# A change to a kernel

A Trainium2 kernel in raw Bass for eight cores. Each change is traced through the code before it is run; then its result is given, and at the end why.

## The inputs

From the reference program:

~~~python
D_MODEL = 1024
BATCH = 8
SEQ = 2048
DEPTH = 2
DEC_BATCH = 128
DEC_SEQ = 8
PAST_LEN = 16384
PAGE_SIZE = 128
SSD_HEAD_DIM = 64
SSD_INNER = D_MODEL
SSD_HEADS = SSD_INNER // SSD_HEAD_DIM
SSD_GROUPS = 4
SSD_STATE = 128
SSD_CONV = 4
SSD_CHUNK = 128
D_XBC = SSD_INNER + 2 * SSD_GROUPS * SSD_STATE
D_SC = D_MODEL
SC_CONV = 3
D_FF = 2816
N_MOD = 9
EPS = 1e-6
D_PROJ = SSD_INNER + D_XBC + SSD_HEADS + 3 * D_SC + 2 * D_MODEL
kernel_name = "hybrid_ssd_shortconv_adaln_decoder_step"
def setup_inputs(seed: int = 0) -> dict:
    key = jax.random.key(seed)
    ks = iter(jax.random.split(key, 40))
    nrm = lambda shape, s: jax.random.normal(next(ks), shape, jnp.float32) * s
    gain = lambda shape: 1.0 + nrm(shape, 0.02)
    dt0 = jnp.exp(jax.random.uniform(next(ks), (DEPTH, SSD_HEADS), jnp.float32,
                                     np.log(1e-3), np.log(1e-1)))
    a0 = jax.random.uniform(next(ks), (DEPTH, SSD_HEADS), jnp.float32, 1.0, 16.0)
    return {
        "x_prompt": nrm((BATCH, SEQ, D_MODEL), 1.0),
        "x_sample": nrm((DEC_BATCH, DEC_SEQ, D_MODEL), 1.0),
        "c_prompt": nrm((BATCH, D_MODEL), 1.0),
        "c_sample": nrm((DEC_BATCH, D_MODEL), 1.0),
        "state_ssm": nrm((DEPTH, DEC_BATCH, SSD_HEADS, SSD_HEAD_DIM, SSD_STATE), 0.3),
        "state_conv_ssd": nrm((DEPTH, DEC_BATCH, SSD_CONV - 1, D_XBC), 1.0),
        "state_conv_short": nrm((DEPTH, DEC_BATCH, SC_CONV - 1, D_SC), 1.0),
        "w_ada": nrm((DEPTH, D_MODEL, N_MOD * D_MODEL), 0.5 * D_MODEL ** -0.5),
        "b_ada": nrm((DEPTH, N_MOD * D_MODEL), 0.02),
        "norm_ffn1": gain((DEPTH, D_MODEL)),
        "norm_mix": gain((DEPTH, D_MODEL)),
        "norm_ffn2": gain((DEPTH, D_MODEL)),
        "ffn1_w_gu": nrm((DEPTH, D_MODEL, 2 * D_FF), D_MODEL ** -0.5),
        "ffn1_w_down": nrm((DEPTH, D_FF, D_MODEL), D_FF ** -0.5),
        "ffn2_w_gu": nrm((DEPTH, D_MODEL, 2 * D_FF), D_MODEL ** -0.5),
        "ffn2_w_down": nrm((DEPTH, D_FF, D_MODEL), D_FF ** -0.5),
        "w_in": nrm((DEPTH, D_MODEL, D_PROJ), D_MODEL ** -0.5),
        "ssd_conv_w": nrm((DEPTH, SSD_CONV, D_XBC), SSD_CONV ** -0.5),
        "ssd_conv_b": nrm((DEPTH, D_XBC), 0.02),
        "ssd_dt_bias": dt0 + jnp.log(-jnp.expm1(-dt0)),
        "ssd_a_log": jnp.log(a0),
        "ssd_d": gain((DEPTH, SSD_HEADS)),
        "ssd_norm": gain((DEPTH, SSD_INNER)),
        "w_out_ssd": nrm((DEPTH, SSD_INNER, D_MODEL), SSD_INNER ** -0.5),
        "sc_conv_w": nrm((DEPTH, SC_CONV, D_SC), SC_CONV ** -0.5),
        "w_out_sc": nrm((DEPTH, D_SC, D_MODEL), D_SC ** -0.5),
        "w_o": nrm((DEPTH, D_MODEL, D_MODEL), D_MODEL ** -0.5),
        "norm_final": gain((D_MODEL,)),
    }
~~~

## The kernel

This version passes the check below. Parts that the changes do not touch are left out, as marked.

~~~python
import numpy as np
from contextlib import ExitStack
import concourse.bass as bass
import concourse.mybir as mybir
from concourse.bass_utils import run_bass_kernel_spmd
F32 = mybir.dt.float32
BF16 = mybir.dt.bfloat16
AF = mybir.ActivationFunctionType
ALU = mybir.AluOpType
NCORES = 8
D = 1024
DFF = 2816
NJ = DFF // 128
LP = 2048
NS = 16
# ... lines 16 to 19 left out
WB = 256
NSLOT = 5
# ... lines 22 to 24 left out
B_OSSD, B_OSC, B_WO, NMIXB = NWIN, NWIN + 4, NWIN + 8, NWIN + 12
SMP = 4
NT = [512, 512, 512, 512, 128]
# ... lines 28 to 53 left out
    def then_inc(self, sig, *names, by=1):
        sig.count += by
        for n in names:
            if self.eng.e is None:
                assert n not in sig.at, n
                sig.at[n] = sig.count
            else:
                assert sig.at[n] == sig.count, n
        if self.ins is not None:
            self.ins.then_inc(sig.h, by)
class Eng:
# ... lines 65 to 67 left out
    def wait_ge(self, sig, name):
        if self.e is None:
            return
        v = sig.count if name is PREV else sig.at[name]
        if v > self.seen.get(sig, 0):
            self.seen[sig] = v
            self.e.wait_ge(sig.h, v)
    def matmul(self, out, lhsT, rhs, start, stop):
        return Ins(self, self.e and self.e.matmul(out, lhsT=lhsT, rhs=rhs, start=start, stop=stop))
# ... lines 77 to 94 left out
    def dma(self, out, in_):
        return Ins(self, self.e and self.e.dma_start(out=out, in_=in_))
class Arena:
# ... lines 98 to 102 left out
    def alloc(self, name, shape, dtype, at=None):
# ... lines 104 to 106 left out
        if at is None:
            at = (self.off + 63) // 64 * 64
            self.off = at + size
        assert at % 32 == 0 and at + size <= self.end, (name, at + size)
# ... lines 111 to 116 stand in the diff
    def __init__(self):
        self.ring = []
# ... lines 119 to 128 left out
    def ffn(self, l, which, tiles, lead, late, mods):
# ... lines 130 to 132 left out
        while jb < NBLK:
            n = lead if jb == 0 and lead else 1
# ... lines 135 to 141 stand in the diff
                self.npair += 1
            if mods and n == 1:
                items.append(self.mod(*mods.pop(0)))
            jb += n
        order = [(m, si) for m in range(8 - late) for si in range(len(tiles))]
        order += [(m, si) for si in range(len(tiles)) for m in range(8 - late, 8)]
# ... lines 148 to 159 left out
    def mixer(self, l, nmods):
        table, n = {}, 0
        for k in range(4):
# ... lines 163 to 166 left out
            base += [("wo", m) for m in range(8)]
            blocks, uses = {}, {}
            for s, (kind, m) in enumerate(base):
                out = []
# ... lines 171 to 177 stand in the diff
                blk = first[kind] // WB + m // 2 if kind in first else {"osc": B_OSC, "ossd": B_OSSD, "wo": B_WO}[kind] + m // 2
                if m % 2 == 0 and kind not in ("gsc", "osc", "gssd", "ossd"):
                    blocks[kind] = self.block("mix", l, blk)
                elif m % 2 == 0 and kind in ("gsc", "gssd"):
                    blocks[kind] = self.block("mix", l, blk)
# ... lines 183 to 195 left out
            for blk, (kk, s, nn) in uses.items():
                if blk is not None:
                    table[kk, s] = [t + (True,) if t[0] == nn else t for t in table[kk, s]]
# ... lines 199 to 205 stand in the diff
    at, pace = (SMP_CHUNK_AT, 1.0) if c == SMP else CHUNK_AT[c]
    return at + int(r * pace + 0.5)
def chunks_at(k, s):
    return [(c, r) for c in list(range(4)) + ([SMP] if k == 0 else []) for r in range(16) if step_slot(c, r) == s]
def seqs_at(k, s):
    return [(b, s - t) for b, t in SEQ_AT[k] if 0 <= s - t < 6]
CAST_GRP = ((C_XBC // WB, 8), (C_Z // WB, 4), (C_SCB // WB, 12), (C_GSC // WB, 4), (B_OSC, 4), (C_GSSD // WB, 4), (B_OSSD, 4), (B_WO, 4))
def cast_grp(b):
    for g, (lo, n) in enumerate(CAST_GRP):
# ... lines 215 to 218 left out
def build_program():
# ... lines 220 to 223 left out
        return nc.dram_tensor(name, list(shape), F32, kind="ExternalInput").ap()
    def dout(name, shape):
        return nc.dram_tensor(name, list(shape), F32, kind="ExternalOutput").ap()
    def dscr(name, shape, dt):
        return nc.dram_tensor(name, list(shape), dt, kind="Internal").ap()
# ... lines 229 to 234 left out
    s0A_in = din("s0A_in", [2, NS, 1024, 128])
# ... lines 236 to 256 left out
    ssm_s_out = dout("ssm_s_out", [2, NS, 1024, 128])
# ... lines 258 to 265 left out
    def pb(b, n=512, off=0):
        return psum[:, b * 512 + off:b * 512 + off + n]
# ... lines 268 to 282 left out
    ones_b = A.alloc("ones_b", [128, 128], BF16)
# ... lines 284 to 296 left out
    n_sq = A.alloc("n_sq", [128, 512], BF16)
    h_tmp = A.alloc("h_tmp", [128, 256], F32)
    n_tmp = [A.alloc(f"n_tmp{i}", [128, 512], F32) for i in range(2)]
    n_rstd = A.alloc("n_rstd", [128, 512], F32)
    PQ = (A.off + 63) // 64 * 64
    REG = {}
    for ri, r in enumerate("PQ"):
        b0 = PQ + 18432 * ri
        REG[r] = [A.alloc(f"{r}0", [128, 8, 512], BF16, at=b0), A.alloc(f"{r}1", [128, 8, 512], BF16, at=b0 + 8192),
                  A.alloc(f"{r}S", [128, 8, 128], BF16, at=b0 + 16384)]
# ... lines 307 to 341 left out
    EXT = []
    for l in range(2):
        b0 = XB + (32768 if l == 0 else 0)
        EXT.append(dict(m1=A.alloc(f"m1_{l}", [128, 8, 512], BF16, at=b0),
# ... lines 346 to 350 left out
                        s0A=[A.alloc(f"s0A{i}_{l}", [128, 8, 128], F32, at=b0 + at) for i, at in enumerate((20480, 24576, 16384))],
# ... lines 352 to 363 left out
    pe_done, act_done, dve_done, pool_done = (sem(n) for n in ("pe_done", "act_done", "dve_done", "pool_done"))
    tab_in, cst_in, wdt_in = sem("tab_in"), sem("cst_in"), sem("wdt_in")
    x_in = [sem(f"x_in{k}") for k in range(5)]
    x_st = [sem(f"x_st{k}") for k in range(4)]
# ... lines 368 to 375 left out
    s0A_ld = [sem(f"s0A_ld{i}") for i in range(3)]
    s0T_ld = [sem(f"s0T_ld{i}") for i in range(3)]
    s0A_st = [sem(f"s0A_st{i}") for i in range(3)]
# ... lines 379 to 383 left out
    FF, MX, NG = {}, {}, {}
    FF[0, 0, 0] = plan.ffn(0, 0, SA, 2, 0, left)
    FF[0, 0, 1] = plan.ffn(0, 0, SB2, 0, 3, [])
    MX[0], NG[0] = plan.mixer(0, list(range(24, 32)))
# ... lines 388 to 392 left out
    MX[1], NG[1] = plan.mixer(1, [])
# ... lines 394 to 400 left out
    def grp_index(l, k, kind, m, q):
        for s in range(88):
            for n, kd, mm_, qq, blk, frees in MX[l][k, s]:
                if (kd, mm_, qq) == (kind, m, q):
                    return n
    def rb_index(l, k, c, half):
        at = 8 * k + 2 * c + half if c != SMP else 8 + half
# ... lines 408 to 417 stand in the diff
            table.setdefault(lo + t * (hi - lo) // n, []).append((jobs[t // 21], t % 21))
    def put(J, slots, table):
        for r, s in enumerate(slots):
            table.setdefault(s, []).append((J, r))
    last = None
    for l in range(2):
# ... lines 424 to 436 stand in the diff
        lay([j0, j1], 14 if l == 0 else 2, 84, t)
        t = JOBS[l, 0, 1] = {}
        jS = job(l, 1, SMP, "f1", l, RP, 2, 6, ("nm", (l, 0, 1), 7))
        lay([jS], 4, 40, t)
        j0 = job(l, 1, 0, "f1", l, RP, 0, 6, ("h", (l, 1, SMP), 7))
        put(j0, [46, 48, 50, 52, 54, 55, 56, 57, 57, 57, 58, 58] + [58] * 4 + [59] * 5, t)
        for k in range(4):
# ... lines 444 to 449 left out
            if k == 3:
                t.clear()
                put(J, [64, 64, 65, 65, 66, 66, 67, 67, 68, 68, 69, 70] + [71, 71, 72, 72, 73, 74, 75, 76, 77], t)
                j3 = job(l, 2, 3, "mx", l, RQ, 1, 6, ("nm", (l, 2, 2), 7))
# ... lines 454 to 457 left out
        jS = job(l, 2, SMP, "mx", l, RQ, 2, 6, ("nm", (l, 2, 3), 7))
# ... lines 459 to 463 left out
        if l == 0:
# ... lines 465 to 467 left out
            last = ("h", (1, 0, SMP), 7)
# ... lines 469 to 476 left out
    def x_wait(e, J, kc):
        l, i, k, st, sl = J["l"], J["i"], J["k"], J["st"], J["sl"]
# ... lines 479 to 486 left out
        elif k in (0, 1):
# ... lines 488 to 498 left out
    def slot_wait(pe, idx):
        if ring[idx][0] == "mix":
            pe.wait_ge(w_copy[idx % NSLOT], ("ld", idx))
        else:
            pe.wait_ge(w_cast[idx % NSLOT], ("ld", idx))
    def free_by(kind, q):
        if kind in ("dt", "z", "c", "gsc", "gssd") or (kind == "xbc" and q == SMP):
            return act_done
        return dve_done
    CHAIN = [(0, c) for c in range(4)] + [(0, SMP)] + [(k, c) for k in range(1, 4) for c in range(4)]
    def chunk(l, k, c):
        RP, RQ = regs(l)
        samp = c == SMP
        cols = slice(0, 128) if samp else slice(128 * c, 128 * c + 128)
        xcA, xcB, X = REG[RQ][0], REG[RQ][1], EXT[l]
        def src(m):
            if samp:
                return X["xbcs"][:, m, :]
            return (xcA[:, m, cols] if m < 8 else xcB[:, m - 8, cols])
        pq = c % 2 if not samp else 0
        tk = tok_s if samp else tok[:, c]
        def cp(g):
            if samp:
                return Cp_s[:, 4 * g:4 * g + 4, :]
            return Cp[g // 2][:, 4 * (g % 2):4 * (g % 2) + 4, :]
        i = CHAIN.index((k, c))
        before = (l,) + CHAIN[i - 1] if i else None
        two = [j for j in CHAIN[:i] if (j[1] % 2 if j[1] != SMP else 0) == pq]
        return dict(id=(l, k, c), l=l, k=k, samp=samp, cols=cols, src=src, xdt=xdt[pq], tok=tk, B=Btok_s if samp else Btok,
                    xd=xdtd_s if samp else xdtd, cp=cp, state=not samp and (k, c) != (0, 0), before=before, xfree=(l,) + two[-1] if two else None,
                    stb=(l,) + [j for j in CHAIN[:i] if j[1] != SMP][-1] if i else None,
                    Rb=[Rb[rb_index(l, k, c, h) % 3] for h in range(2)], rb=[rb_index(l, k, c, h) for h in range(2)],
                    sz=REG[RP][1], last=(not samp and c == 3))
# ... lines 532 to 537 left out
        for it in items:
# ... lines 539 to 546 left out
        return next(it for it in FF[l, which, g] if it[0] == "pair")[5]
    def wv(blk):
        return wview[blk % NSLOT]
# ... lines 550 to 574 left out
    LASTG, free_of = {}, {}
# ... lines 576 to 590 left out
    def before_in_bank4(c, what):
        order = sorted([(step_slot(i, 0), 0, i, "T") for i in range(4)] + [(step_slot(i, 13), 1, i, "gn") for i in range(4)])
# ... lines 593 to 595 left out
    cb4 = pb(6).rearrange("p (g f) -> p g f", g=4)
# ... lines 597 to 602 left out
    def pe_program(pe):
        def norm(J, r):
            if r == 10:
                l, i, k = J["id"]
                if J["bank"] == 5:
# ... lines 608 to 615 stand in the diff
                pe.wait_ge(act_done, ("scT",))
            if midx >= 6:
                pe.wait_ge(dve_done, ("modevac", midx - (6 if midx < 8 else 1)))
            for cc in range(2):
                for kc in range(8):
                    i = pe.matmul(pb(mod_bank(midx), 17, 17 * cc), wv(blk)[:, kc, 128 * cc:128 * cc + 128], scT[:, kc, :], kc == 0, kc == 7)
            i.then_inc(pe_done, ("modmm", midx), ("rel", blk))
        def ffn(l, which, g):
            tiles, i, seen = tiles_of(g), 2 * which, set()
            reg = regs(l)[0 if which == g else 1]
# ... lines 626 to 630 left out
            for s, it in in_order(FF[l, which, g]):
# ... lines 632 to 635 left out
                elif it[0] == "pair":
# ... lines 637 to 646 left out
                    for kc in range(8):
                        h_wait(pe, l, i, k, kc)
                        mm = pe.matmul(pb(p % 2, nt), wv(bg)[:, kc, 128 * jj:128 * jj + 128], H[:, kc, :], kc == 0, kc == 7)
# ... lines 650 to 653 left out
                    for kc in range(8):
                        mm = pe.matmul(pb(2 + p % 2, nt), wv(bu)[:, kc, 128 * jj:128 * jj + 128], H[:, kc, :], kc == 0, kc == 7)
                    mm.then_inc(pe_done, ("up", p), *([("rel", bu)] if done else []), *([("hdone", l, which, k)] if pend[si] == p else []))
                else:
                    _, m, si, w, d, done = it
                    k, nt = tiles[si], NT[tiles[si]]
                    pe.wait_ge(wd_in[w % 3], ("wd", w))
                    if d >= 2:
                        pe.wait_ge(dve_done, ("res", d - 2))
                    for j in range(NJ):
# ... lines 664 to 669 stand in the diff
            q = SMP if samp else k
            if r == 0:
                if C["before"] is not None:
                    pe.wait_ge(dve_done, ("xdtd", C["before"]))
                if samp or c == 0:
                    if C["stb"] is not None:
                        pe.wait_ge(dve_done, ("yn", C["stb"]))
                    pe.wait_ge(dve_done, ("tok", l, q))
                else:
                    what, i = before_in_bank4(c, "T")
# ... lines 680 to 691 stand in the diff
                if C["stb"] is not None:
                    pe.wait_ge(dve_done, ("supd", C["stb"], 1))
                pe.wait_ge(dve_done, ("tok", l, q))
                Mt = pb16(5, 512).rearrange("p (g f) -> p g f", g=4)
# ... lines 696 to 709 stand in the diff
                pe.wait_ge(dve_done, ("xdtd", cid))
                if half:
                    pe.wait_ge(dve_done, ("supd", cid, 0))
                for gg in range(2):
                    g = 2 * half + gg
                    i = pe.matmul(pb(5, 256, 256 * gg), C["B"][:, g, :], C["xd"][:, 4 * g:4 * g + 4, :].rearrange("p a b -> p (a b)"), True, True)
# ... lines 716 to 757 left out
        def seq(l, k, b, r):
            if r == 1:
                pe.wait_ge(s0T_ld[b % 3], ("s0T", l, b))
                pe.wait_ge(dve_done, ("evac", (l, 0, SMP), 1) if k == 0 else ("yn", (l, k, 3)))
                if b > 0:
                    pe.wait_ge(dve_done, ("ys", l, b - 1))
                t = s0T_of(l, b)
                for h in range(16):
                    pe.wait_ge(pool_done, ("cp", (l, 0, SMP), h // 4))
                    i = pe.matmul(yo8[64 * (h % 2):64 * (h % 2) + 64, h // 2, :], t[:, 64 * h:64 * h + 64], Cp_s[:, h, 8 * b:8 * b + 8], True, True)
                i.then_inc(pe_done, ("yo", l, b))
                pe.wait_ge(act_done, ("Bm", l, b))
                for half in range(2):
                    if b > 0:
                        pe.wait_ge(dve_done, ("sadd", l, b - 1, half))
                    for j in range(4 * half, 4 * half + 4):
                        i = pe.matmul(snp4[half][:, j % 4, :], xdtd_s[:, 2 * j:2 * j + 2, :].rearrange("p a b -> p (a b)"), EXT[l]["Bm"][:, j // 2, :], True, True)
                    i.then_inc(pe_done, ("snp", l, b, half))
        def group(l, k, n, kind, m, q, blk, frees):
            RP, RQ = regs(l)
            X, nt, ps = EXT[l], NT[q], psum[:, n % 4 * 512:n % 4 * 512 + NT[q]]
            if n >= 4:
                pe.wait_ge(free_of[l, n - 4], ("free", l, n - 4))
            if blk is not None:
                slot_wait(pe, blk)
            if kind == "mod":
                for cc in range(2):
                    for kc in range(8):
                        i = pe.matmul(pb(n % 4, 17, 17 * cc), wv(blk)[:, kc, 128 * cc:128 * cc + 128], scT[:, kc, :], kc == 0, kc == 7)
            elif kind == "dt":
                pe.wait_ge(wdt_in, ("wdt",))
                H = REG[RP][2] if q == SMP else REG[RP][0]
                for kc in range(8):
                    h_wait(pe, l, 1, q, kc)
                    i = pe.matmul(pbp(n % 4, 16, nt), wdt[:, l, 16 * kc:16 * kc + 16], H[:, kc, :], kc == 0, kc == 7)
            elif kind == "osc":
                H = X["vTs"] if q == SMP else X["vT"]
                for kc in range(8):
                    pe.wait_ge(dve_done, ("v", l, q, kc))
                    i = pe.matmul(ps, wv(blk)[:, kc, 128 * (m % 2):128 * (m % 2) + 128], H[:, kc, :], kc == 0, kc == 7)
            elif kind == "ossd":
                H = REG[RQ][2] if q == SMP else REG[RP][1]
                pe.wait_ge(dve_done, ("sfin", l) if q == SMP else ("yn", (l, k, 3)))
                for kc in range(8):
                    i = pe.matmul(ps, wv(blk)[:, kc, 128 * (m % 2):128 * (m % 2) + 128], H[:, kc, :], kc == 0, kc == 7)
            elif kind == "wo":
                H = X["m1s"] if q == SMP else X["m1"]
                for kc in range(8):
                    pe.wait_ge(pool_done, ("m1", l, q, kc))
                    i = pe.matmul(ps, wv(blk)[:, kc, 128 * (m % 2):128 * (m % 2) + 128], H[:, kc, :], kc == 0, kc == 7)
            else:
                H = REG[RP][2] if q == SMP else REG[RP][0]
                for kc in range(8):
                    i = pe.matmul(ps, wv(blk)[:, kc, 128 * (m % 2):128 * (m % 2) + 128], H[:, kc, :], kc == 0, kc == 7)
            names = [("grp", l, n)]
            if frees:
                names.append(("rel", blk))
# ... lines 815 to 820 stand in the diff
                    for J, r in JOBS["mix", l, k].get(s, []):
                        norm(J, r)
                    for c, r in chunks_at(k, s):
# ... lines 824 to 831 stand in the diff
                        pe.wait_ge(dve_done, ("ys", l, NS - 1))
                        for g in range(4):
                            for a in range(2):
# ... lines 835 to 841 stand in the diff
                norm(JOBS["first"], 10)
        for l in range(2):
# ... lines 844 to 849 left out
    def act_program(act):
        def norm(J, r):
            l, i, k = J["id"]
            nt, x = NT[k], xt(J["st"], J["sl"], k)
            if r < 8:
                x_wait(act, J, r)
                if r < 3 and J["after"] is not None:
# ... lines 857 to 865 stand in the diff
                act.act(J["rstd"][:, 0:nt], pb(J["bank"], nt), AF.Ln, bias=EPS).then_inc(act_done, ("ln", J["id"]))
                act.wait_ge(act_done, ("ln", J["id"]))
                act.act(J["rstd"][:, 0:nt], J["rstd"][:, 0:nt], AF.Exp, scale=-0.5).then_inc(act_done, ("rstd", J["id"]))
# ... lines 869 to 899 left out
        def scan(C, r):
            cid, l = C["id"], C["l"]
            samp, c, k = C["samp"], C["id"][2], C["k"]
# ... lines 903 to 936 left out
        def mixer(l):
            RP, RQ = regs(l)
            X = EXT[l]
# ... lines 940 to 1109 left out
        J = JOBS["end"]
        norm(J, 7)
        final_scale(7)
        norm(J, 11)
    def dve_program(dve):
# ... lines 1115 to 1121 stand in the diff
                dve.wait_ge(dve_done, PREV)
                dve.tt(out[:, 0:nt], rstd[:, 0:nt], tmp[kc % 2][:, 0:nt], ALU.add).then_inc(dve_done, ("sum", J["id"], kc))
            elif 12 <= r < 20 and l < 2:
# ... lines 1125 to 1132 stand in the diff
                    dve.wait_ge(act_done, ("h", J["id"], kc - 2))
                dve.tt(tmp[kc % 2][:, 0:nt], x[:, kc, :], rstd[:, 0:nt], ALU.mult).then_inc(dve_done, ("nm", J["id"], kc))
            if 13 <= r and l < 2 and k == SMP:
                kc = r - 13
                t = seq3(tmp[kc % 2][:, 0:nt])
# ... lines 1138 to 1184 left out
        def ffn(l, which, g):
            tiles, i, seen = tiles_of(g), 2 * which, set()
            for s, it in in_order(FF[l, which, g]):
                for J, r in hooks(JOBS[l, which, g], s, seen):
                    norm(J, r)
                if it[0] == "mod":
                    _, ml, cb, blk, midx = it
# ... lines 1192 to 1204 left out
                    resid(l, i, "f1" if which == 0 else "f2", tiles[si], m, pb(4 + d % 2, NT[tiles[si]]), ("res", d))
# ... lines 1206 to 1210 left out
        def scan(C, r):
# ... lines 1212 to 1214 left out
            if r == 1:
                T = pb16(4).rearrange("p (h f) -> p h f", h=16)
# ... lines 1217 to 1270 left out
        def seq(l, k, b, r):
            if r not in (2, 3):
                return
            sA = EXT[l]["s0A"][b % 3]
            half = r - 2
            if half == 0:
                sl = slice(8 * b, 8 * b + 8)
                dve.wait_ge(pe_done, ("yo", l, b))
                dve.wait_ge(dve_done, ("evac", (l, 0, SMP), 1))
                dve.tt(ySacc[:, :, sl], ySacc[:, :, sl], yo8, ALU.add).then_inc(dve_done, ("ys", l, b))
            dve.wait_ge(cd_in, ("cd", l))
            dve.wait_ge(cd_in2, ("cd", l))
            dve.wait_ge(s0A_ld[b % 3], ("s0A", l, b))
            dve.wait_ge(pe_done, ("snp", l, b, half))
            for j in range(4 * half, 4 * half + 4):
                i = dve.stt(sA[:, j, :], sA[:, j, :], cdA[:, j, b:b + 1], snp4[half][:, j % 4, :], ALU.mult, ALU.add)
                i.then_inc(dve_done, *([("sadd", l, b, half)] if j % 4 == 3 else []))
        def mixer(l):
            RP, RQ = regs(l)
            X = EXT[l]
# ... lines 1291 to 1393 left out
            def carry_s(k):
                w = [vecsT[:, :, V_SCW(l, kk):V_SCW(l, kk) + 1] for kk in range(2)]
                tmp = h_tmp[:, 48:56].unsqueeze(2)
# ... lines 1397 to 1435 left out
            for k in range(4):
                tl = [SMP, 0] if k == 0 else [k]
                for s in range(89):
# ... lines 1439 to 1446 left out
                    if k == 3 and s == 0:
                        dve.wait_ge(dve_done, ("ys", l, NS - 1))
                        dve.wait_ge(act_done, ("z", l, SMP, 7))
                        dve.tt(ySacc[:], ySacc[:], REG[RQ][2][:], ALU.mult).then_inc(dve_done, ("ysz", l))
# ... lines 1451 to 1453 left out
                    if s == 8:
                        for q in tl:
# ... lines 1456 to 1462 stand in the diff
                        dve.cast(tok[:], pb(5, 320).rearrange("p (c a b) -> p c a b", c=4, a=5)[:, :, 0:5:2, :]).then_inc(dve_done, ("tok", l, k))
                        if k == 0:
                            dve.cast(tok_s[:], pb(5, 80, 320).rearrange("p (a b) -> p a b", a=5)[:, 0:5:2, :]).then_inc(dve_done, ("tok", l, SMP))
# ... lines 1466 to 1474 left out
        J = JOBS["first"]
        for r in range(9):
            norm(J, r)
        for it in mods0:
            _, ml, cb, blk, midx = it
# ... lines 1480 to 1489 left out
        J = JOBS["end"]
# ... lines 1491 to 1493 left out
        kind = what[0]
# ... lines 1495 to 1503 left out
    def pool_program(pool):
        def load(idx):
            if idx < len(ring) and ring[idx][0] != "mix":
                if idx >= NSLOT:
                    pool.wait_ge(pe_done, ("rel", idx - NSLOT))
                pool.dma(wslot[idx % NSLOT][:], weights(ring[idx])).then_inc(w_cast[idx % NSLOT], ("ld", idx), by=16)
# ... lines 1510 to 1513 left out
        def cast_block(l, b):
            if b < NWIN:
                src = w_in[l, b]
            elif b < B_OSC:
                src = w_out_ssd[l, b - B_OSSD]
            elif b < B_WO:
                src = w_out_sc[l, b - B_OSC]
            else:
                src = w_o[l, b - B_WO]
            g = cast_grp(b)
            lastb = CAST_GRP[g][0] + CAST_GRP[g][1] - 1
            pool.dma(wscr[l, b], src).then_inc(scr_cast[l][g], *([("cast", l, g)] if b == lastb else []), by=16)
        def ffn(l, which, g):
# ... lines 1527 to 1533 stand in the diff
                    downs.setdefault(it[1], it[3])
            nlead = 2 * len(tiles_of(g)) * (NBLK - 2)
            for s, it in in_order(items):
                if s > at:
                    at = s
                    for _ in range(pace[s]):
# ... lines 1540 to 1548 left out
                    if which == 0 and g == 1 and s == 40:
                        X = EXT[l]
# ... lines 1551 to 1562 left out
        def load_rb(l, idx):
            r = idx - 34 * l
            k, at = (0, r) if r < 10 else ((r - 2) // 8, (r - 2) % 8)
            samp = r in (8, 9)
            half = at % 2
            src = ascr_s[8 * half:8 * half + 8, :] if samp else ascr[k % 2, at // 2, 8 * half:8 * half + 8, :]
            pool.wait_ge(as_out if samp else a_out, ("ascr", l, SMP if samp else k))
            pool.dma(Rb[idx % 3][:].rearrange("p a b -> p (a b)"), src.rearrange("h l -> (h l)").partition_broadcast(128)).then_inc(rb_in[idx % 3], ("rb", idx), by=16)
        def next_rb(C, half):
            l, k, idx = C["l"], C["k"], C["rb"][half] + 3
# ... lines 1573 to 1586 left out
        def cp(C, g):
# ... lines 1588 to 1603 left out
        def scan(C, r):
# ... lines 1605 to 1609 left out
            elif r == 4:
                cp(C, 0)
                cp(C, 1)
# ... lines 1613 to 1615 left out
            elif r == 6:
                cp(C, 2)
# ... lines 1618 to 1629 stand in the diff
            pool.dma(s0T_of(l, b), s0T_in[l, b]).then_inc(s0T_ld[b % 3], ("s0T", l, b), by=16)
# ... lines 1631 to 1641 stand in the diff
            late = list(late_casts) if l == 0 else []
# ... lines 1643 to 1649 stand in the diff
                        for q in tl:
                            pool.wait_ge(dve_done, ("p2", l, q))
                            if q == SMP:
                                pool.dma(ascr_s, acumT_s).then_inc(as_out, ("ascr", l, q), by=16)
                            else:
                                pool.dma(ascr[k % 2].rearrange("c h l -> h c l"), acumT.rearrange("h (c l) -> h c l", c=4)).then_inc(a_out, ("ascr", l, k), by=16)
                    if s == 18:
                        if k > 0:
                            pool.wait_ge(pool_done, PREV)
                            pool.wait_ge(act_done, ("ea", (l, k - 1, 3), 1))
                            pool.wait_ge(act_done, ("ea", (l, 0, SMP), 1))
                        for idx in bfirst(l, k):
                            load_rb(l, idx)
# ... lines 1663 to 1681 stand in the diff
                            load_s0T(l, b)
                    for b, r in seqs_at(k, s):
                        seq(l, k, b, r)
                    for n, kind, m, q, blk, frees in MX[l].get((k, s), []):
# ... lines 1686 to 1699 left out
        def x_first(k):
            pool.dma(xt("f1", 0, k), xsrc[:, :, T0[k]:T0[k] + NT[k]]).then_inc(x_in[k], ("xin", k), by=16)
        for idx in range(NSLOT):
            if idx == 3:
# ... lines 1704 to 1713 stand in the diff
                    ffn(l, which, g)
                if which == 0:
                    mixer(l)
        for kc in (3, 6):
            pool.wait_ge(act_done, ("fs", kc))
            pool.wait_ge(act_done, ("rstd", (2, 0, 1)))
            x = xap("f2", 1, 1, kc)
            pool.tt(x, x, end_rstd[:], ALU.mult).then_inc(pool_done, ("nm", (2, 0, 1), kc))
    def sp_program(sp):
        xsrc = xT_in.rearrange("(kc p) t -> p kc t", p=128)
        ysrc = yT_out.rearrange("(kc p) t -> p kc t", p=128)
        def load(idx):
            if idx < len(ring) and ring[idx][0] == "mix":
                sp.wait_ge(pe_done, ("rel", idx - NSLOT))
                _, l, b = ring[idx]
                sp.wait_ge(scr_cast[l][cast_grp(b)], ("cast", l, cast_grp(b)))
                sp.dma(wslot[idx % NSLOT][:], wscr[l, b]).then_inc(w_copy[idx % NSLOT], ("ld", idx), by=16)
        def x_first(k):
            sp.dma(xt("f1", 0, k), xsrc[:, :, T0[k]:T0[k] + NT[k]]).then_inc(x_in[k], ("xin", k), by=16)
        def store_x(l, k, st):
            sp.wait_ge(dve_done, ("x", st, l, k, 7))
            sp.dma(xscr[k], xt(st, l, k)).then_inc(x_st[k], ("xst", l, k), by=16)
        def load_x(l, k, st):
            sp.dma(xt(st, l, k), xscr[k]).then_inc(x_ld[k], ("xld", l, k), by=16)
        def final(k):
            sp.wait_ge(dve_done, ("nm", (2, 0, k), 7))
# ... lines 1740 to 1748 stand in the diff
                    sp.wait_ge(pe_done, ("grp", l, NG[l] - 1))
                    for i in range(3):
                        sp.wait_ge(s0A_st[i], ("sst", l, 15 - (15 - i) % 3))
                    sp.wait_ge(o_csss, ("csss", l))
                    for k in (0, 1):
                        sp.wait_ge(x_st[k], ("xst", l, k))
                        load_x(l, k, "f2")
                if (l, which, g) == (1, 1, 1) and it[0] == "down" and it[1] in (1, 3, 4) and it[2] == 0:
# ... lines 1757 to 1766 stand in the diff
                        sp.wait_ge(x_st[k - 1], ("xst", l, k - 1))
                        sp.wait_ge(x_st[k + 1], ("xst", l, k + 1))
                        load_x(l, k + 1, "mx")
                    if k == 0 and s == 26:
                        sp.wait_ge(pool_done, ("csxu", l, 15))
                        sp.dma(csx_s_out[l], X["csx"][:]).then_inc(o_csxs, ("csxs", l), by=16)
# ... lines 1773 to 1775 left out
                    if k == 3 and s == 52:
                        sp.wait_ge(act_done, ("cssu", l, 7))
                        sp.dma(css_s_out[l], X["css"][:]).then_inc(o_csss, ("csss", l), by=16)
                        sp.wait_ge(act_done, ("hs", l, 3, 7))
                        sp.dma(css_p_out[l], hist_s[:]).then_inc(o_cssp, ("cssp", l), by=16)
# ... lines 1781 to 1787 stand in the diff
            sp.dma(dst[:], src).then_inc(tab_in, *([("tab",)] if i == 2 else []), by=16)
        for i, (dst, src) in enumerate(((consts, consts_in), (xbcv, xbcv_in), (dtb, dtb_in), (a_col, alog_in))):
            sp.dma(dst[:], src).then_inc(cst_in, *([("cst",)] if i == 3 else []), by=16)
# ... lines 1791 to 1797 left out
        for part in range(4):
            for kc in (2 * part, 2 * part + 1):
                sp.wait_ge(pool_done if kc in (3, 6) else dve_done, ("nm", (2, 0, 1), kc))
            sl = slice(2 * part, 2 * part + 2)
# ... lines 1802 to 1887 left out
        st = np.asarray(inp["state_ssm"][:, NS * i:NS * (i + 1)]).reshape(2, NS, 1024, 128)
# ... lines 1889 to 1914 left out
~~~

## The check

Each version is built for the chip and then run in the instruction-level simulator with its race detector on. The run must end, and the outputs must be finite and agree with the reference within bounds. A version can fail by a data race, a semaphore race, a deadlock, NaN or inf, wrong values, a read of memory that it has not written, or a refusal by the build. The simulator fills memory that was never written with NaN and refuses most reads of bytes that still belong to an earlier tile.

## Change 1, to the kernel above

~~~diff
--- before.py
+++ after.py
@@ -111,6 +111,7 @@
         self.n += 1
         return self.nc.alloc_sbuf_tensor_at(f"{name}_{self.n}", list(shape), dtype, offset=at)
 SA, SB2 = (2, 3, SMP), (0, 1)
+MOD_AT = (50, 58, 66, 74)
 NBLK = DFF // WB
 NBT = D // WB
 class Plan:
@@ -135,7 +136,7 @@
             b = [(self.block("g", l, which, jb + q), self.block("u", l, which, jb + q)) for q in range(n)]
             order = [(q, jj, si) for q in range(n) for jj in range(2) for si in range(len(tiles))]
             if n > 1:
-                order.sort(key=lambda o: o[2])
+                order.sort(key=lambda o: (0, 2, 1)[o[2]])
             for i, (q, jj, si) in enumerate(order):
                 done = not any(o[0] == q for o in order[i + 1:])
                 items.append(("pair", 2 * (jb + q) + jj, si, jj, b[q], self.npair, done))
@@ -171,7 +172,7 @@
                 smp = (k == 0 and s < 24) or (k == 3 and s >= 24)
                 if s == 0:
                     out += [("dt", 0, q, None) for q in ([SMP, 0] if k == 0 else [k])]
-                if l == 0 and k < 2 and s >= 80 and s % 2 == 0 and nmods:
+                if l == 0 and k < 2 and s in MOD_AT and nmods:
                     cb = nmods.pop(0)
                     out.append(("mod", cb, k, self.block("ada", l, cb)))
                 first = {"xbc": C_XBC, "z": C_Z, "c": C_SCC, "h": C_SCH, "b": C_SCB, "gsc": C_GSC, "gssd": C_GSSD}
@@ -199,7 +200,7 @@
         return {key: [t if len(t) == 6 else t + (False,) for t in v] for key, v in table.items()}, n
 def spread(n, slots):
     return [(i + 1) * n // slots - i * n // slots for i in range(slots)]
-CHUNK_AT = ((24, 1.25), (34, 1.2), (44, 1.0), (52, 0.9))
+CHUNK_AT = ((24, 1.25), (34, 1.2), (45, 1.0), (54, 0.75))
 SMP_CHUNK_AT = 66
 SEQ_AT = {0: [(0, 77), (1, 80), (2, 83)], 1: [(3 + i, 66 + 3 * i) for i in range(7)], 2: [(10 + i, 67 + 3 * i) for i in range(6)], 3: []}
 def step_slot(c, r):
@@ -408,10 +409,12 @@
         return 34 * l + at + (2 if k > 0 else 0)
     def regs(l):
         return ("P", "Q") if l == 0 else ("Q", "P")
-    def job(l, i, k, st, sl, reg, idx, bank, after):
+    def job(l, i, k, st, sl, reg, idx, bank, after, each=False):
         sq, tmp, rstd = (end_sq, end_tmp, end_rstd) if bank == 7 else (n_sq, n_tmp, n_rstd)
-        return dict(id=(l, i, k), l=l, i=i, k=k, st=st, sl=sl, dst=REG[reg][idx], bank=bank, after=after, sq=sq, tmp=tmp, rstd=rstd)
+        return dict(id=(l, i, k), l=l, i=i, k=k, st=st, sl=sl, dst=REG[reg][idx], bank=bank, after=after, sq=sq, tmp=tmp, rstd=rstd, each=each)
     JOBS = {}
+    sq_each = [v for t in (n_tmp[0], n_tmp[1], n_rstd) for v in (t[:].bitcast(BF16)[:, 0:512], t[:].bitcast(BF16)[:, 512:1024])]
+    sq_each += [n_sq[:], h_tmp[:].bitcast(BF16)]
     def lay(jobs, lo, hi, table):
         n = 21 * len(jobs)
         for t in range(n):
@@ -424,13 +427,13 @@
         RP, RQ = regs(l)
         t = JOBS[l, 0, 0] = {}
         if l == 0:
-            j2 = job(0, 0, 2, "f1", 0, RP, 0, 6, None)
-            j3 = job(0, 0, 3, "f1", 0, RP, 1, 6, ("nm", (0, 0, 2), 7))
-            jS = job(0, 0, SMP, "f1", 0, RP, 2, 6, ("nm", (0, 0, 3), 7))
+            j2 = job(0, 0, 2, "f1", 0, RP, 0, 6, None, True)
+            jS = job(0, 0, SMP, "f1", 0, RP, 2, 6, ("nm", (0, 0, 2), 7), True)
+            j3 = job(0, 0, 3, "f1", 0, RP, 1, 6, ("h", (0, 0, SMP), 7), True)
             JOBS["first"] = j2
-            put(j3, [0] * 6 + [1] * 6 + [2] * 5 + [3] * 4, t)
-            put(jS, [4] * 7 + [5] * 4 + [6] * 4 + [7] * 6, t)
-            last = ("h", (0, 0, SMP), 7)
+            put(jS, [0] * 9 + [1] * 5 + [2] * 7, t)
+            put(j3, [3] * 10 + [6] * 1 + [7] * 10, t)
+            last = ("nm", (0, 0, 3), 7)
         xs = ("f1", 0) if l == 0 else ("f2", 0)
         j0 = job(l, 0, 0, *xs, RQ, 0, 6, last)
         j1 = job(l, 0, 1, *xs, RQ, 1, 6, ("nm", (l, 0, 0), 7))
@@ -608,8 +611,14 @@
                     pe.wait_ge(act_done, ("Btok", (l, 0, SMP) if (i, k) == (1, 1) else (l, k - 1 if i == 1 else 3, 3)))
                 if J["bank"] == 7:
                     pe.wait_ge(dve_done, ("evac", (1, 3, 3), 1))
-                pe.wait_ge(dve_done, ("sum", J["id"], 7))
-                pe.matmul(pb(J["bank"], NT[k]), ones_b[:], J["sq"][:, 0:NT[k]], True, True).then_inc(pe_done, ("stat", J["id"]))
+                if J["each"]:
+                    for kc in range(8):
+                        pe.wait_ge(act_done, ("sq", J["id"], kc))
+                        mm = pe.matmul(pb(J["bank"], NT[k]), ones_b[:], sq_each[kc][:, 0:NT[k]], kc == 0, kc == 7)
+                    mm.then_inc(pe_done, ("stat", J["id"]))
+                else:
+                    pe.wait_ge(dve_done, ("sum", J["id"], 7))
+                    pe.matmul(pb(J["bank"], NT[k]), ones_b[:], J["sq"][:, 0:NT[k]], True, True).then_inc(pe_done, ("stat", J["id"]))
         def mod(l, cb, blk, midx):
             slot_wait(pe, blk)
             if midx == 0:
@@ -664,6 +673,17 @@
                         pe.wait_ge(dve_done, ("hj", l, which, k, j))
                         mm = pe.matmul(pb(4 + d % 2, nt), wdq[w % 3][:, j, :], hid[si][:, j, :], j == 0, j == NJ - 1)
                     mm.then_inc(pe_done, ("down", d), *([("wdrel", w)] if done else []))
+        def cb(C):
+            l, k, src = C["l"], C["k"], C["src"]
+            if C["before"] is not None:
+                pe.wait_ge(dve_done, ("mt", C["before"], 3))
+            if C["id"][2] == 0 and k > 0:
+                pe.wait_ge(dve_done, ("sadd", l, SEQ_AT[k - 1][-1][0], 1))
+            for m in range(8, 16):
+                pe.wait_ge(act_done, ("xc", l, SMP if C["samp"] else k, m))
+            for g in range(4):
+                i = pe.matmul(cb4[:, g, :], src(8 + g), src(12 + g), True, True)
+            i.then_inc(pe_done, ("CB", C["id"]))
         def scan(C, r):
             cid, l, k, src = C["id"], C["l"], C["k"], C["src"]
             samp, c = C["samp"], C["id"][2]
@@ -680,12 +700,14 @@
                     pe.wait_ge(dve_done, ("yn" if what == "gn" else "xdtd", (l, k, i)))
                 if c == 0 and k > 0:
                     pe.wait_ge(dve_done, ("sfin", l) if k == 3 else ("ys", l, SEQ_AT[k - 1][-1][0]))
-                for m in range(16):
+                for m in range(8):
                     pe.wait_ge(act_done, ("xc", l, q, m))
                 T = pb16(4).rearrange("p (m f) -> p m f", m=8)
                 for m in range(8):
                     i = pe.transpose(T[:, m, :], src(m), ident_b[:])
                 i.then_inc(pe_done, ("T", cid))
+            elif r == 1 and c != 0:
+                cb(C)
             elif r == 3:
                 if C["before"] is not None:
                     pe.wait_ge(act_done, ("Btok", C["before"]))
@@ -696,14 +718,6 @@
                 for g in range(4):
                     i = pe.transpose(Mt[:, g, :], src(8 + g), ident_b[:])
                 i.then_inc(pe_done, ("Mt", cid))
-            elif r == 1:
-                if C["before"] is not None:
-                    pe.wait_ge(dve_done, ("mt", C["before"], 3))
-                if c == 0 and k > 0:
-                    pe.wait_ge(dve_done, ("sadd", l, SEQ_AT[k - 1][-1][0], 1))
-                for g in range(4):
-                    i = pe.matmul(cb4[:, g, :], src(8 + g), src(12 + g), True, True)
-                i.then_inc(pe_done, ("CB", cid))
             elif r in (5, 8) and not samp:
                 half = r // 8
                 pe.wait_ge(act_done, ("Btok", cid))
@@ -815,6 +829,18 @@
             if kind in OKIND and LASTG[l, kind, q] == n:
                 names.append((OKIND[kind], l, q) if kind != "gssd" else ("hdone", l, "mx", q))
             i.then_inc(pe_done, *names)
+        def first_wo(l, k, n, ends):
+            blk, frees = ends
+            for b in range(2):
+                pe.wait_ge(free_of[l, n + b - 4], ("free", l, n + b - 4))
+            slot_wait(pe, blk)
+            for lo, hi in ((0, 6), (6, 8)):
+                for b in range(2):
+                    for kc in range(lo, hi):
+                        pe.wait_ge(pool_done, ("m1", l, k, kc))
+                        i = pe.matmul(pb((n + b) % 4), wv(blk)[:, kc, 128 * b:128 * b + 128], EXT[l]["m1"][:, kc, :], kc == 0, kc == 7)
+                    if hi == 8:
+                        i.then_inc(pe_done, ("grp", l, n + b), *([("rel", blk)] if b and frees else []))
         def mixer(l):
             for k in range(4):
                 for s in range(89):
@@ -824,8 +850,10 @@
                         scan(chunk(l, k, c), r)
                     for b, r in seqs_at(k, s):
                         seq(l, k, b, r)
-                    if s == 10:
+                    if s == 15:
                         tok_rows(l, k)
+                    if s == 26:
+                        cb(chunk(l, k, 0))
                     if k == 3 and s == 2:
                         pe.wait_ge(act_done, ("ssq", l))
                         pe.wait_ge(dve_done, ("yn", (l, 2, 3)))
@@ -835,7 +863,11 @@
                                 i = pe.matmul(gn4[:, g, :], ones_b[:], y_sq[:, 2 * g + a, :], a == 0, a == 1)
                         i.then_inc(pe_done, ("sgn", l))
                     for n, kind, m, q, blk, frees in MX[l].get((k, s), []):
-                        group(l, k, n, kind, m, q, blk, frees)
+                        if kind == "wo" and m < 2 and k < 3:
+                            if m == 0:
+                                first_wo(l, k, n, (blk, MX[l][k, s + 1][-1][5]))
+                        else:
+                            group(l, k, n, kind, m, q, blk, frees)
         for i, it in enumerate(mods0):
             mod(*it[1:])
             if i == 5:
@@ -857,9 +889,9 @@
                     act.wait_ge(dve_done, J["after"])
                     if J["after"][0] == "nm" and J["after"][1][0] < 2:
                         act.wait_ge(act_done, ("h", J["after"][1], 7))
-                if r >= 3:
+                if r >= 3 and not J["each"]:
                     act.wait_ge(dve_done, ("sum", J["id"], r - 2))
-                o = J["rstd"] if r == 0 else J["tmp"][r % 2]
+                o = sq_each[r] if J["each"] else J["rstd"] if r == 0 else J["tmp"][r % 2]
                 act.act(o[:, 0:nt], x[:, r, :], AF.Square).then_inc(act_done, ("sq", J["id"], r))
             elif r == 11:
                 act.wait_ge(pe_done, ("stat", J["id"]))
@@ -1115,7 +1147,7 @@
         def norm(J, r):
             l, i, k = J["id"]
             nt, x, tmp, rstd = NT[k], xt(J["st"], J["sl"], k), J["tmp"], J["rstd"]
-            if 2 <= r <= 8:
+            if 2 <= r <= 8 and not J["each"]:
                 kc = r - 1
                 out = rstd if kc < 7 else J["sq"]
                 dve.wait_ge(act_done, ("sq", J["id"], kc))
@@ -1125,8 +1157,10 @@
                 kc = r - 12
                 x_wait(dve, J, kc)
                 dve.wait_ge(act_done, ("rstd", J["id"]))
-                if kc < 2:
+                if kc < 2 and not J["each"]:
                     dve.wait_ge(dve_done, ("sum", J["id"], 7))
+                elif kc < 2:
+                    dve.wait_ge(pe_done, ("stat", J["id"]))
                 elif k == SMP:
                     dve.wait_ge(dve_done, ("h", J["id"], kc - 2))
                 else:
@@ -1456,7 +1490,7 @@
                             n_ = dendT_s if q == SMP else dendT
                             dve.wait_ge(act_done, ("dend", l, q) if q == SMP else ("dend", l, q, 3))
                             dve.tt(n_, n_, dt64(q), ALU.mult).then_inc(dve_done, ("p5", l, q))
-                    if s == 11:
+                    if s == 16:
                         dve.wait_ge(pe_done, ("tokT", l, k))
                         if k > 0:
                             dve.wait_ge(pool_done, ("seg", (l, k - 1, 3), 3))
@@ -1527,7 +1561,8 @@
             items = FF[l, which, g]
             n = sum(it[0] != "mod" for it in items)
             todo = list(casts.get((l, which, g), []))
-            pace = spread(len(todo), n)
+            hold = 14 if (l, which, g) == (0, 0, 0) else 0
+            pace = [0] * hold + spread(len(todo), n - hold)
             downs, prev, at = {}, None, -1
             for it in items:
                 if it[0] == "down":
@@ -1618,12 +1653,6 @@
                 cp(C, 3)
                 sdec(C, 1)
                 next_rb(C, 1)
-        def load_s0A(l, b):
-            if b >= 3:
-                pool.wait_ge(s0A_st[b % 3], ("sst", l, b - 3))
-            elif l > 0:
-                pool.wait_ge(s0A_st[b % 3], ("sst", 0, 15 - (15 - b) % 3))
-            pool.dma(EXT[l]["s0A"][b % 3][:], s0A_in[l, b].rearrange("(j p) n -> p j n", p=128)).then_inc(s0A_ld[b % 3], ("s0A", l, b), by=16)
         def load_s0T(l, b):
             if b >= 3:
                 pool.wait_ge(pe_done, ("yo", l, b - 3))
@@ -1631,11 +1660,6 @@
         def seq(l, k, b, r):
             if r == 2 and (b + 3) in [x for x, _ in SEQ_AT[k]]:
                 load_s0T(l, b + 3)
-            if r == 3 and 1 <= b and b + 2 < NS:
-                load_s0A(l, b + 2)
-            if r == 4:
-                pool.wait_ge(dve_done, ("sadd", l, b, 1))
-                pool.dma(ssm_s_out[l, b].rearrange("(j p) n -> p j n", p=128), EXT[l]["s0A"][b % 3][:]).then_inc(s0A_st[b % 3], ("sst", l, b), by=16)
         def mixer(l):
             RP, RQ = regs(l)
             X = EXT[l]
@@ -1643,7 +1667,7 @@
             for k in range(4):
                 tl = [SMP, 0] if k == 0 else [k]
                 for s in range(89):
-                    if k == 0 and late and s >= 8 and s % 4 == 0:
+                    if k == 0 and late and s % 3 == 2:
                         pool.wait_ge(pe_done, ("grp", l, MX[l][0, s - 1][-1][0]))
                         cast_block(*late.pop(0))
                     if s == 7:
@@ -1663,19 +1687,13 @@
                     if k == 0 and s == 24:
                         pool.wait_ge(act_done, ("etot", l))
                         pool.dma(escr, etot[:]).then_inc(e_out, ("etot", l), by=16)
-                    if k == 0 and s == 30:
-                        load_s0A(l, 0)
-                        load_s0A(l, 1)
+                    if k == 0 and s == 50:
                         pool.wait_ge(e_out, ("etot", l))
                         for half in range(2):
                             src = escr.rearrange("(j two) b -> two j b", two=2)[half].unsqueeze(0).to_broadcast([64, 8, 16])
                             pool.dma(cdA[64 * half:64 * half + 64, :, :], src).then_inc((cd_in, cd_in2)[half], ("cd", l), by=16)
                     for c, r in chunks_at(k, s):
                         scan(chunk(l, k, c), r)
-                    if k == 0 and s == 76:
-                        pool.wait_ge(pe_done, ("Y", (l, 0, SMP), 1))
-                        pool.wait_ge(pool_done, ("cp", (l, 0, SMP), 3))
-                        load_s0A(l, 2)
                     if k < 3 and s == (74 if k == 0 else 62):
                         pool.wait_ge(dve_done, ("mt", (l, 0, SMP) if k == 0 else (l, k, 3), 3))
                         for b, _ in SEQ_AT[k][:3]:
@@ -1704,10 +1722,11 @@
                 x_first(2)
             load(idx)
         for i, it in enumerate(mods0):
+            load(it[3] + NSLOT)
             if i == 4:
+                x_first(SMP)
+            if i == 6:
                 x_first(3)
-                x_first(SMP)
-            load(it[3] + NSLOT)
         for l in range(2):
             for which in range(2):
                 for g in range(2):
@@ -1740,9 +1759,10 @@
             sp.dma(ysrc[:, :, T0[k]:T0[k] + NT[k]], xt("f2", 1, k)).then_inc(o_y[k], ("y", k), by=16)
         def ffn(l, which, g):
             for s, it in in_order(FF[l, which, g]):
-                if (l, which, g) == (0, 0, 0) and it[0] == "pair" and s in (6, 10):
+                if (l, which, g) == (0, 0, 0) and it[0] == "pair" and s == 3:
                     sp.wait_ge(pe_done, ("gate", it[5]))
-                    x_first(0 if s == 6 else 1)
+                    x_first(0)
+                    x_first(1)
                 if which == 0 and g == 1 and s in (2, 10):
                     store_x(l, 2 if s == 2 else 3, "f1")
                 if which == 1 and g == 0 and s == 1:
@@ -1757,10 +1777,33 @@
                     final({1: 2, 3: 3, 4: SMP}[it[1]])
                 for b in freed(it):
                     load(b + NSLOT)
+        def load_s0A(l, b):
+            if b >= 3:
+                sp.wait_ge(s0A_st[b % 3], ("sst", l, b - 3))
+            elif l > 0:
+                sp.wait_ge(s0A_st[b % 3], ("sst", 0, 15 - (15 - b) % 3))
+            sp.dma(EXT[l]["s0A"][b % 3][:], s0A_in[l, b].rearrange("(j p) n -> p j n", p=128)).then_inc(s0A_ld[b % 3], ("s0A", l, b), by=16)
+        def seq(l, b, r):
+            if r == 4:
+                sp.wait_ge(dve_done, ("sadd", l, b, 1))
+                sp.dma(ssm_s_out[l, b].rearrange("(j p) n -> p j n", p=128), EXT[l]["s0A"][b % 3][:]).then_inc(s0A_st[b % 3], ("sst", l, b), by=16)
+            if r == 3 and 1 <= b and b + 2 < NS:
+                load_s0A(l, b + 2)
         def mixer(l):
             X = EXT[l]
             for k in range(4):
-                for s in range(88):
+                for s in range(89):
+                    if k == 0 and s == 56:
+                        for i in (2, 3):
+                            sp.wait_ge(x_st[i], ("xst", l, i))
+                        load_s0A(l, 0)
+                        load_s0A(l, 1)
+                    if k == 0 and s == 76:
+                        sp.wait_ge(pe_done, ("Y", (l, 0, SMP), 1))
+                        sp.wait_ge(pool_done, ("cp", (l, 0, SMP), 3))
+                        load_s0A(l, 2)
+                    for b, r in seqs_at(k, s):
+                        seq(l, b, r)
                     if k in (1, 2) and s == 3:
                         store_x(l, k - 1, "mx")
                     if k in (1, 2) and s == 12:
@@ -1781,7 +1824,7 @@
                     if k == 3 and s == 66:
                         sp.wait_ge(dve_done, ("supd", (l, 3, 3), 1))
                         sp.dma(ssm_p_out[l], sT[:]).then_inc(o_ssmp, ("ssmp", l), by=16)
-                    for n, kind, m, q, blk, frees in MX[l][k, s]:
+                    for n, kind, m, q, blk, frees in MX[l].get((k, s), []):
                         if frees:
                             load(blk + NSLOT)
         for i, (dst, src) in enumerate(((cT, cT_in), (badaT, badaT_in), (vecsT, vecsT_in))):
~~~

### Trace

1. Hunks in order.
- `MOD_AT`; lead order key `(0, 2, 1)[o[2]]`; mixer mod groups move from slots 80..86 to 50, 58, 66, 74.
- `CHUNK_AT` for chunks 2 and 3.
- `each` and `sq_each`: eight bf16 squares over `n_tmp`, `n_rstd`, `n_sq`, `h_tmp`; new job slots, `last`.
- PE: eight stat matmuls into bank 6; `cb` split from `scan`; `first_wo`; `tok_rows` 10 to 15, `cb` of chunk 0 at 26.
- ACT and DVE: the `each` branches; DVE tok evacuation 11 to 16.
- Pool: `hold`; s0A loads and stores removed; late casts at `s % 3 == 2`; `cdA` at 50; x loads reordered.
- SP: x 0 and 1 at s 3; s0A traffic; range 89.

2. Lead order. `SA` is (2, 3, SMP), so keys 0, 2, 1 give pairs 0..3 on tile 2, 4..7 on SMP, 8..11 on tile 3. `done` is computed after the sort: q 0 closes at index 9, q 1 at 11. `jS` has 9+5+7 = 21 slots and `j3` has 10+1+10 = 21. The SMP `h` lands in slot 2, before pair 4. Tile 3's stat (r 10) falls in slot 6 and its `h` in slot 7, before pair 8. No engine meets a gate before its hooks.

3. `sq_each` sizes: each [128,512] fp32 view gives 1024 bf16 columns, halved into 512; `h_tmp` has 256 fp32, so 512 bf16. Eight disjoint views, r 0..7. Is a square overwritten before the stat reads it? ACT Ln writes `n_rstd` after waiting `("stat", id)`, which the last of the eight matmuls increments. DVE nm 0 and 1 write `tmp` after `rstd` and `stat`. Both close.

4. Does the next job's square overwrite live data? `jS` has `after` nm 7 of tile 2, and ACT also waits `("h", ..., 7)`, so `n_tmp` and `n_rstd` are free. `j3` has `after = ("h", (0,0,SMP), 7)`, signalled by DVE, the reader of SMP's tmp. `last` becomes nm 7 of tile 3; `j0` again waits both nm 7 and ACT's h 7. The `sum` names vanish for `each` jobs; all three printed waits on `sum` are guarded by `not J["each"]`. The uses of `h_tmp` at this early phase outside the printed lines are left out; the printed one is in the mixer's `carry_s`, much later.

5. Bank 6 accumulation: `kc == 0` starts and `kc == 7` stops, one group. Tile 2's Ln reading bank 6 precedes its `rstd`, nm and h, which the SMP squares wait for. The PSUM page's rule that the first matmul of a group clears the bits is kept.

6. x loads. Pool issues SMP at `i == 4` and tile 3 at `i == 6`. If `mods0` had fewer than seven entries, tile 3 would never load. The wait `midx - (6 if midx < 8 else 1)` points to eight initial mods, and two 1024-wide vectors in 256-wide blocks make eight. SP waits gate at s 3; the first twelve items are pairs, so both loads are issued.

7. Mixer mods. `nmods` is 24..31, eight; four positions in each of k 0 and 1 empty it. Banks follow `n % 4`, with `free_of[l, n-4]`, so renumbering carries through. Blocks are allocated in slot order, and the loaders follow `frees`.

8. Chunk slots. c2 is 45+r. c3 is 54, 55, 56, 56, 57, 58, 59, 59, 60, 61, 62, 62, 63, 64, 65, 65. Bank 4 order: T0 24, T1 34, gn0 40, T2 45, gn1 50, T3 54, gn2 58, gn3 64; the same sequence as with 44 and 52. The question is whether gn2 at 58 waits on an `xdtd` issued too late. T3's r 1, where `xdtd` is issued, is in slot 55, before gn2 at 58; before, r 1 was 53 with gn2 at 57, so `xdtd` is still issued first. SMP starts at 66, after c3 ends at 65. At r 3 (56), c3 waits `supd` of c2, whose PE half 1 is at 53.

9. `cb`. For c 0 it runs at slot 26, others at r 1; SMP has c not 0, so it is issued once each. It waits `xc` 8..15 itself, since r 0 now waits only 0..7. The r 3 transposes read `src(8+g)`: chunk 0's r 3 is int(27.75+0.5) = 28, after 26. Waits on `mt` and `sadd` moved along. A consumer of CB in slots 25..27 waits only on PE reaching slot 26, whose groups up to there need earlier evacuations.

10. `tok_rows` at 15 and cast at 16 precede the first `tok` wait at 24. The chunks' own bank 5 use starts at r 3, slot 28. The body of `tok_rows` is left out.

11. `first_wo`. At slot 80 m is 0, at 81 m is 1; the last entry of slot 81 is wo m 1. k is below 3, so one q and 512 columns. Banks n%4 and (n+1)%4 are distinct, so the two interleaved groups do not clear each other. Are both banks free? `free_of` is waited for n-4 and n-3. Group n-3 does not depend on n, so no cycle. `grp` n and n+1 are both incremented, and `rel` once at b 1.

12. Late casts. New counts by slot s are floor((s-2)/3)+1 against floor((s-8)/4)+1, never fewer, and the last possible slot is 86. Each waits the group of slot s-1, by when Pool has issued its own steps through s-1. `hold` leaves pace with 14 + (n-14) = n entries and the full spread.

13. s0A on SP. Loads 0 and 1 at slot 56 follow `x_st` 2 and 3, so the old x tiles have been read out. Load 2 keeps the two waits, `Y` and `cp` 3. Sequences: b 0, 1, 2 at 77, 80, 83. Store 0 at 81; load 3 at 83 waits sst 0. Load 4 at 86 waits sst 1, stored at 84. Middle: b 3 at 66 in k 1, load 5 at 69 waits sst 2, stored at 87 of k 0. b 9 at 84 stores at 88, which range 89 reaches. Last: b 13 loads 15; b 15 starts at 82, stores at 86. The load follows the full store count on the same slot, as the DMA page of the Trainium skill requires between two dependent DMAs.

14. Does SP blocking on `sadd` starve weights? At slot t+4 SP waits DVE's slot t+3 step, which precedes that slot's groups. PE therefore needs blocks through slot t+2, whose loads SP issued at earlier `frees`. At slot 76 PE likewise needs only earlier loads. No cycle. `MX.get` covers slot 88. The removed Pool waits on `sadd` served only the store; load reuse now waits in SP.

15. `cdA` at 50 still precedes first use at 79, and DVE waits both `cd_in` and `cd_in2`.

16. Weighing: nothing traced breaks. The riskiest new access is the s0A 0 and 1 load from SP over former x tiles, closed by `sp.wait_ge(x_st[i], ("xst", l, i))`; next is `sq_each` over `n_rstd`, closed by the `stat` wait. Remaining doubt lies in left-out users of `h_tmp` and of the s0A region. The forecast is a pass.

Verdict before the run: it passes the check (chance of passing: 84 in 100).

### Result

The version failed with a data race.

~~~text
RaceCondition: Single-core race (core 0)
READ(ones_b_13_55) without proper synchronization with prior op WRITE(ones_b_13_55) which is DVE instruction #1, but this READ is only synchronized with DVE instructions through #0.
Prior Instruction I-30400 : DVE Memset out=[dt.bfloat16@ones_b_13_55_set:[[128, 128], [1, 128]]] mode=Const constant=14976  update:S[dve_done]++1
Current Instruction I-256 :  PE Matmult out=[dt.float32@psum_set+3072:[[4096, 128], [1, 512]]] in=[dt.bfloat16@n_tmp0_30_72_set:[[1024, 128], [1, 512]], dt.bfloat16@ones_b_13_55_set:[[128, 128], [1, 128]]] start_tensor_calc=True stop_tensor_calc=False tile_size=(128, 128) tile_position=(0, 0) 
~~~

## Trying a fix

The message names `PE Matmult` reading `ones_b`, bf16 `n_tmp0` as moving operand and `psum+3072`, which is 6 * 512, bank 6, with start True and stop False. That is kc 0 of the new stat group of `JOBS["first"]`, issued at `i == 5`. The writer is the DVE memset, instruction #1; PE is ordered only through DVE #0. The old `pe.wait_ge(dve_done, ("sum", J["id"], 7))` came after that memset in DVE's count. The change replaced it with `("sq", J["id"], kc)` on `act_done`, which orders the squares but not `ones_b`. A repair must order PE after DVE #1 before the first stat. `("modevac", 0)` does so: PE already issued mod 0, and mod 6 waits this name anyway. Placed in the `each` branch, it serves all three jobs; later readers keep DVE waits.

~~~diff
--- before.py
+++ after.py
@@ -613,4 +613,5 @@
                     pe.wait_ge(dve_done, ("evac", (1, 3, 3), 1))
                 if J["each"]:
+                    pe.wait_ge(dve_done, ("modevac", 0))
                     for kc in range(8):
                         pe.wait_ge(act_done, ("sq", J["id"], kc))
~~~

The count of `("modevac", 0)` lies past the memset, so the first stat matmul is ordered after `ones_b` is written. The evacuation needs `("modmm", 0)`, which PE issued earlier, so a deadlock is unlikely, though DVE's evacuation lines are left out. No increment, space or bank is added. What remains is a second fault that this early race hid: left-out users of `h_tmp`, or the s0A loads moved to SP over regions with other former readers. Chance of passing: 72 in 100.

The patched version deadlocked.

~~~text
DeadlockException: Deadlock detected!
simulate(): machine quiescent with 5 timeline(s) still parked — deadlock:
  Core 0: DVE waits for ACT, ACT waits for PE, PE waits for DVE.
  Core 0: DVE is stuck at I-33361 (EventSemaphore, just before kernel.py:84): act_done (Sem101) is 1097 and must be >= 1098. ACT I-27334 (Activation, kernel.py:80) would add 1, but comes 1 instruction after I-27333, where ACT is stuck; 1442 more instructions would add to it.
  Core 0: ACT is stuck at I-27333 (EventSemaphore, just before kernel.py:80): pe_done (Sem100) is 943 and must be >= 944. PE I-9712 (Matmult, kernel.py:76) would add 1, but comes 15 instructions after I-9697, where PE is stuck; 1465 more instructions would add to it.
[cut]
~~~

### A second try, on top of the first

The `ones_b` race is gone; another fault it hid now shows. PE is stuck at I-9697 on DVE, 15 instructions before the matmul that ACT needs, the distance across eight alternating `h_wait` and matmul pairs of a gate. DVE waits for ACT (1097 of 1098), ACT for PE (943 of 944). A count of PE increments puts this likely in the lead of `FF[0, 1, 0]`. `order.sort(key=lambda o: (0, 2, 1)[o[2]])` reorders every lead, but the change swapped the jobs only in `JOBS[0, 0, 0]`. In `mixer` input 2, `jS` still comes after `("nm", (l, 2, 3), 7)`, so PE likely meets the SMP gate before issuing that job's stat. The sort must match each job order: the new key belongs only to layer 0, `which` 0. This also covers layer 1.

~~~diff
--- before.py
+++ after.py
@@ -137,5 +137,5 @@
             order = [(q, jj, si) for q in range(n) for jj in range(2) for si in range(len(tiles))]
             if n > 1:
-                order.sort(key=lambda o: (0, 2, 1)[o[2]])
+                order.sort(key=lambda o: (0, 2, 1)[o[2]] if (l, which) == (0, 0) else o[2])
             for i, (q, jj, si) in enumerate(order):
                 done = not any(o[0] == q for o in order[i + 1:])
~~~

Every lead but the first returns to tile order 2, 3, SMP, which its unchanged job slots fit; the first keeps SMP second, where `jS` now precedes `j3`. Block order, pair indices and buffers stay consistent, as all engines walk the same plan. The first ffn and most of mixer 0 evidently ran already. Left to doubt are the end of the run and layer 1, above all the s0A loads from SP over regions with earlier readers. Chance of passing: 82 in 100.

The patched version passed the check.

The pass bears out both edits: the first alone removed the race, and the second, added to it, removed the deadlock. The patched version was not run on a chip. It cures both faults, but `("modevac", 0)` also makes the first stat wait for an evacuation, more than the Memset needs. Later leads give up the SMP-second order; swapping their jobs might serve instead. That `FF[0, 1, 0]` was the stuck lead rests partly on left-out lines, as do the lead and job order of tiles 2, 3 and SMP for input 0 of layer 1.

## Why change 1 failed

Each operand's writer must be ordered before the read, and one wait may cover several writers. The replaced wait on `("sum", J["id"], 7)` named a later DVE count, so it covered the Memset as well as the squares' sum. This rule comes from the code and the first message.

The second rule comes from the code and the next two runs: the lead's tile order and its jobs' order are one contract among in-order engines. A gate placed ahead of its tile's stat in PE's program cannot be freed by a job that needs that stat. Before the change, sort key `o[2]` agreed with the job orders that are printed.

The architecture page of the Trainium skill calls unsynchronised concurrent access a real hazard, so a chip is exposed to stale ones; how often the early Memset would lose was not run.

The trace in hindsight. Step 4 stopped short at a sentence that is true of the printed lines: "The `sum` names vanish for `each` jobs; all three printed waits on `sum` are guarded by `not J["each"]`." It checked that no wait lacked an increment, but did not ask what else the removed PE wait ordered. Step 5 then looked at the same eight matmuls only for their use of bank 6, and no step asked who writes `ones_b`.

The printed code showed the gap: the `each` branch adds only `act_done` waits, `ones_b[:]` is an operand, and the first stat comes at `if i == 5`, before `if midx >= 6` brings the first printed DVE wait of `mod`.

Step 2 concluded "No engine meets a gate before its hooks" from the slots of `FF[0, 0, 0]` alone. The sort line tested neither `l` nor `which`, and the second run shows that the wider order deadlocks. The printed `jS` of input 2, still after tile 3, was there to compare.

Step 16's "nothing traced breaks" and its forecast of a pass were false. It ranked the s0A loads and `sq_each` as the riskiest accesses, and neither those nor its doubt about `h_tmp` was what failed.

To carry over. When a change replaces a wait with one on another engine's semaphore, list every operand of the instructions behind it, constants included, and find for each the wait that still covers its writer at the first use. When it edits a shared helper, trace every call that takes the edited branch, not only the one the change was made for.
